# Second buffer for the transposed expert activations, with the PE order inside an expert pair rearranged around it

A Trainium2 kernel in raw Bass, reviewed for correctness before it was run.

## The reference

~~~python
import jax, jax.numpy as jnp
from jax import lax
import numpy as np
D_MODEL = 1024
BATCH = 1
SEQ = 256
DEPTH = 1
MEM_LEN = 256
MOBA_HEAD_DIM = 64
MOBA_HEADS = (D_MODEL // 2) // MOBA_HEAD_DIM
MOBA_WIDTH = MOBA_HEADS * MOBA_HEAD_DIM
MOBA_BLOCK = 256
MOBA_TOPK = 3
MOBA_Q_CHUNK = 16
GDN_HEAD_DIM = 128
GDN_HEADS = (D_MODEL // 2) // GDN_HEAD_DIM
GDN_WIDTH = GDN_HEADS * GDN_HEAD_DIM
GDN_CONV = 4
GDN_CHUNK = 64
MIX_WIDTH = MOBA_WIDTH + GDN_WIDTH
IN_SPLITS = [MOBA_WIDTH, MOBA_WIDTH, MOBA_WIDTH, 3 * GDN_WIDTH, GDN_WIDTH, GDN_HEADS, GDN_HEADS]
IN_PROJ_WIDTH = sum(IN_SPLITS)
XATTN_HEADS = 4
XATTN_HEAD_DIM = 128
XATTN_WIDTH = XATTN_HEADS * XATTN_HEAD_DIM
N_EXPERTS = 32
TOP_K = 4
D_FF_EXPERT = D_MODEL
SWIGLU_LIMIT = 7.0
SWIGLU_ALPHA = 1.702
MOE_BLOCK = 128
RMS_EPS = 1e-6
kernel_name = 'hybrid_moba_gdn_moe_block'
def rms_norm(x, g):
    xf = x.astype(jnp.float32)
    y = xf * lax.rsqrt(jnp.mean(xf * xf, axis=-1, keepdims=True) + RMS_EPS)
    return (y * g.astype(jnp.float32)).astype(x.dtype)
def l2norm(x):
    xf = x.astype(jnp.float32)
    return (xf * lax.rsqrt(jnp.sum(xf * xf, axis=-1, keepdims=True) + RMS_EPS)).astype(x.dtype)
def split_last(t, sizes):
    return jnp.split(t, np.cumsum(sizes)[:-1].tolist(), axis=-1)
def moba_attention(q, k, v):
    B, S, H, d = q.shape
    s_pad = -(-S // MOBA_BLOCK) * MOBA_BLOCK
    pad = ((0, 0), (0, s_pad - S), (0, 0), (0, 0))
    q, k, v = (jnp.pad(t, pad).transpose(0, 2, 1, 3) for t in (q, k, v))
    nb = s_pad // MOBA_BLOCK
    k_sel_n = min(MOBA_TOPK, nb)
    k_blk = k.reshape(B, H, nb, MOBA_BLOCK, d)
    v_blk = v.reshape(B, H, nb, MOBA_BLOCK, d)
    k_mean = jnp.mean(k_blk.astype(jnp.float32), axis=3)
    gate = jnp.einsum('bhsd,bhnd->bhsn', q.astype(jnp.float32), k_mean)
    q_blk = jnp.arange(s_pad) // MOBA_BLOCK
    past = jnp.arange(nb)[None, :] < q_blk[:, None]
    gate = jnp.where(past[None, None], gate, -jnp.inf)
    _, sel_idx = lax.top_k(gate, k_sel_n)
    sel_valid = jnp.arange(k_sel_n)[None, :] < q_blk[:, None]
    scale = d ** -0.5
    b_ix = jnp.arange(B)[:, None, None, None]
    h_ix = jnp.arange(H)[None, :, None, None]
    def chunk_attend(c):
        start = c * MOBA_Q_CHUNK
        q_c = lax.dynamic_slice_in_dim(q, start, MOBA_Q_CHUNK, axis=2)
        sel_c = lax.dynamic_slice_in_dim(sel_idx, start, MOBA_Q_CHUNK, axis=2)
        valid_c = lax.dynamic_slice_in_dim(sel_valid, start, MOBA_Q_CHUNK, axis=0)
        blk = start // MOBA_BLOCK
        k_own = lax.dynamic_index_in_dim(k_blk, blk, axis=2, keepdims=False)
        v_own = lax.dynamic_index_in_dim(v_blk, blk, axis=2, keepdims=False)
        k_g = k_blk[b_ix, h_ix, sel_c]
        v_g = v_blk[b_ix, h_ix, sel_c]
        s_sel = jnp.einsum('bhqd,bhqkjd->bhqkj', q_c, k_g).astype(jnp.float32) * scale
        s_sel = jnp.where(valid_c[None, None, :, :, None], s_sel, -jnp.inf)
        s_sel = s_sel.reshape(B, H, MOBA_Q_CHUNK, k_sel_n * MOBA_BLOCK)
        q_pos = start + jnp.arange(MOBA_Q_CHUNK)
        k_pos = blk * MOBA_BLOCK + jnp.arange(MOBA_BLOCK)
        s_own = jnp.einsum('bhqd,bhjd->bhqj', q_c, k_own).astype(jnp.float32) * scale
        s_own = jnp.where((k_pos[None, :] <= q_pos[:, None])[None, None], s_own, -jnp.inf)
        p = jax.nn.softmax(jnp.concatenate([s_sel, s_own], axis=-1), axis=-1).astype(v.dtype)
        p_sel = p[..., :k_sel_n * MOBA_BLOCK].reshape(B, H, MOBA_Q_CHUNK, k_sel_n, MOBA_BLOCK)
        p_own = p[..., k_sel_n * MOBA_BLOCK:]
        return (jnp.einsum('bhqkj,bhqkjd->bhqd', p_sel, v_g)
                + jnp.einsum('bhqj,bhjd->bhqd', p_own, v_own))
    out = lax.map(chunk_attend, jnp.arange(s_pad // MOBA_Q_CHUNK))
    out = out.transpose(1, 0, 3, 2, 4).reshape(B, s_pad, H, d)
    return out[:, :S]
def causal_short_conv(x, w):
    S = x.shape[1]
    xp = jnp.pad(x, ((0, 0), (GDN_CONV - 1, 0), (0, 0)))
    return sum(w[j] * xp[:, j:j + S] for j in range(GDN_CONV))
def gated_delta_rule(q, k, v, g, beta):
    B, S, H, dk = q.shape
    dv = v.shape[-1]
    out_dtype = v.dtype
    C = GDN_CHUNK
    N = S // C
    f32 = jnp.float32
    def to_chunks(t):
        t = jnp.moveaxis(t.astype(f32), 2, 1)
        return t.reshape(B, H, N, C, *t.shape[3:])
    q, k, v, g, beta = (to_chunks(t) for t in (q, k, v, g, beta))
    q = q * dk ** -0.5
    g = jnp.cumsum(g, axis=-1)
    idx = jnp.arange(C)
    causal = idx[:, None] >= idx[None, :]
    strict = idx[:, None] > idx[None, :]
    decay = jnp.exp(jnp.where(causal, g[..., :, None] - g[..., None, :], -jnp.inf))
    k_beta = k * beta[..., None]
    a_strict = jnp.where(strict, jnp.einsum('bhnid,bhnjd->bhnij', k_beta, k) * decay, 0.0)
    rhs = jnp.concatenate([v * beta[..., None], k_beta * jnp.exp(g)[..., None]], axis=-1)
    uw = lax.linalg.triangular_solve(a_strict + jnp.eye(C, dtype=f32), rhs,
                                     left_side=True, lower=True, unit_diagonal=True)
    u, w = uw[..., :dv], uw[..., dv:]
    qk = jnp.einsum('bhnid,bhnjd->bhnij', q, k) * decay
    g_last = g[..., -1]
    q_dec = q * jnp.exp(g)[..., None]
    k_dec = k * jnp.exp(g_last[..., None] - g)[..., None]
    xs = tuple(jnp.moveaxis(t, 2, 0) for t in (u, w, qk, q_dec, k_dec, g_last))
    def step(state, inp):
        u_n, w_n, qk_n, qd_n, kd_n, gl_n = inp
        v_new = u_n - jnp.einsum('bhck,bhkv->bhcv', w_n, state)
        o_n = (jnp.einsum('bhck,bhkv->bhcv', qd_n, state)
               + jnp.einsum('bhij,bhjv->bhiv', qk_n, v_new))
        state = state * jnp.exp(gl_n)[..., None, None] + jnp.einsum('bhck,bhcv->bhkv', kd_n, v_new)
        return state, o_n
    _, o = lax.scan(step, jnp.zeros((B, H, dk, dv), f32), xs)
    o = o.transpose(1, 0, 3, 2, 4).reshape(B, S, H, dv)
    return o.astype(out_dtype)
def gated_deltanet(qkv, z, b, a, conv_w, A_log, dt_bias, norm_g):
    B, S, _ = qkv.shape
    qkv = jax.nn.silu(causal_short_conv(qkv, conv_w))
    q, k, v = (t.reshape(B, S, GDN_HEADS, GDN_HEAD_DIM) for t in jnp.split(qkv, 3, axis=-1))
    q, k = l2norm(q), l2norm(k)
    beta = jax.nn.sigmoid(b.astype(jnp.float32))
    g = -jnp.exp(A_log.astype(jnp.float32)) * jax.nn.softplus(a.astype(jnp.float32) + dt_bias.astype(jnp.float32))
    o = gated_delta_rule(q, k, v, g, beta)
    o = rms_norm(o, norm_g) * jax.nn.silu(z).reshape(B, S, GDN_HEADS, GDN_HEAD_DIM)
    return o.reshape(B, S, GDN_WIDTH)
def parallel_mixer(h, w_in, conv_w, A_log, dt_bias, gdn_norm_g, moba_norm_g, w_out):
    B, S, _ = h.shape
    proj = h @ w_in
    mq, mk, mv, gqkv, gz, gb, ga = split_last(proj, IN_SPLITS)
    heads = lambda t: t.reshape(B, S, MOBA_HEADS, MOBA_HEAD_DIM)
    o_moba = moba_attention(heads(mq), heads(mk), heads(mv)).reshape(B, S, MOBA_WIDTH)
    o_moba = rms_norm(o_moba, moba_norm_g)
    o_gdn = gated_deltanet(gqkv, gz, gb, ga, conv_w, A_log, dt_bias, gdn_norm_g)
    return jnp.concatenate([o_moba, o_gdn], axis=-1) @ w_out
def memory_cross_attention(h, m, w_q, w_kv, w_o):
    B, S, _ = h.shape
    M = m.shape[1]
    q = (h @ w_q).reshape(B, S, XATTN_HEADS, XATTN_HEAD_DIM)
    k, v = (t.reshape(B, M, XATTN_HEADS, XATTN_HEAD_DIM) for t in jnp.split(m @ w_kv, 2, axis=-1))
    s = jnp.einsum('bshd,bmhd->bhsm', q, k).astype(jnp.float32) * XATTN_HEAD_DIM ** -0.5
    p = jax.nn.softmax(s, axis=-1).astype(v.dtype)
    o = jnp.einsum('bhsm,bmhd->bshd', p, v).reshape(B, S, XATTN_WIDTH)
    return o @ w_o
def moe_ffn(h, router_w, router_b, w_gate_up, b_gate_up, w_down, b_down):
    B, S, D = h.shape
    T = B * S
    hf = h.reshape(T, D)
    logits = (hf @ router_w + router_b).astype(jnp.float32)
    top_logits, top_idx = lax.top_k(logits, TOP_K)
    gates = jax.nn.softmax(top_logits, axis=-1).astype(h.dtype)
    n_rows = T * TOP_K
    flat_e = top_idx.reshape(-1)
    flat_tok = jnp.arange(n_rows, dtype=jnp.int32) // TOP_K
    flat_gate = gates.reshape(-1)
    order = jnp.argsort(flat_e)
    e_sorted = flat_e[order]
    counts = jnp.bincount(flat_e, length=N_EXPERTS)
    padded = (counts + MOE_BLOCK - 1) // MOE_BLOCK * MOE_BLOCK
    group_start = jnp.cumsum(counts) - counts
    padded_end = jnp.cumsum(padded)
    padded_start = padded_end - padded
    dest = padded_start[e_sorted] + (jnp.arange(n_rows) - group_start[e_sorted])
    n_blocks = -(-n_rows // MOE_BLOCK) + N_EXPERTS
    R = n_blocks * MOE_BLOCK
    row_tok = jnp.zeros((R,), jnp.int32).at[dest].set(flat_tok[order])
    row_gate = jnp.zeros((R,), h.dtype).at[dest].set(flat_gate[order])
    block_expert = jnp.minimum(
        jnp.searchsorted(padded_end, jnp.arange(n_blocks) * MOE_BLOCK, side='right'), N_EXPERTS - 1)
    x_rows = hf[row_tok].reshape(n_blocks, MOE_BLOCK, D)
    def expert_block(args):
        xb, e = args
        gu = xb @ w_gate_up[e] + b_gate_up[e]
        gate, up = gu[..., :D_FF_EXPERT], gu[..., D_FF_EXPERT:]
        gate = jnp.minimum(gate, SWIGLU_LIMIT)
        up = jnp.clip(up, -SWIGLU_LIMIT, SWIGLU_LIMIT)
        act = (up + 1.0) * gate * jax.nn.sigmoid(SWIGLU_ALPHA * gate)
        return act @ w_down[e] + b_down[e]
    y_rows = lax.map(expert_block, (x_rows, block_expert))
    y = jnp.zeros_like(hf).at[row_tok].add(y_rows.reshape(R, D) * row_gate[:, None])
    return y.reshape(B, S, D)
def setup_inputs(seed: int = 0) -> dict:
    key = jax.random.key(seed)
    ks = jax.random.split(key, 32)
    f32 = jnp.float32
    nrm = lambda k, shape, s: jax.random.normal(k, shape, f32) * s
    gain = lambda k, n: 1.0 + 0.01 * jax.random.normal(k, (DEPTH, n), f32)
    L = DEPTH
    dt = jnp.exp(jax.random.uniform(ks[6], (L, GDN_HEADS), f32, np.log(1e-3), np.log(1e-1)))
    return {
        'x': nrm(ks[0], (BATCH, SEQ, D_MODEL), 1.0),
        'mem': nrm(ks[1], (BATCH, MEM_LEN, D_MODEL), 1.0),
        'norm_mix_g': gain(ks[2], D_MODEL),
        'w_in': nrm(ks[3], (L, D_MODEL, IN_PROJ_WIDTH), D_MODEL ** -0.5),
        'gdn_conv_w': nrm(ks[4], (L, GDN_CONV, 3 * GDN_WIDTH), GDN_CONV ** -0.5),
        'gdn_A_log': jnp.log(jax.random.uniform(ks[5], (L, GDN_HEADS), f32, 1.0, 16.0)),
        'gdn_dt_bias': dt + jnp.log(-jnp.expm1(-dt)),
        'gdn_norm_g': gain(ks[7], GDN_HEAD_DIM),
        'moba_norm_g': gain(ks[8], MOBA_WIDTH),
        'w_out': nrm(ks[9], (L, MIX_WIDTH, D_MODEL), MIX_WIDTH ** -0.5),
        'norm_xattn_g': gain(ks[10], D_MODEL),
        'norm_mem_g': gain(ks[11], D_MODEL),
        'xattn_w_q': nrm(ks[12], (L, D_MODEL, XATTN_WIDTH), D_MODEL ** -0.5),
        'xattn_w_kv': nrm(ks[13], (L, D_MODEL, 2 * XATTN_WIDTH), D_MODEL ** -0.5),
        'xattn_w_o': nrm(ks[14], (L, XATTN_WIDTH, D_MODEL), XATTN_WIDTH ** -0.5),
        'norm_ffn_g': gain(ks[15], D_MODEL),
        'router_w': nrm(ks[16], (L, D_MODEL, N_EXPERTS), D_MODEL ** -0.5),
        'router_b': nrm(ks[17], (L, N_EXPERTS), 0.01),
        'w_gate_up': nrm(ks[18], (L, N_EXPERTS, D_MODEL, 2 * D_FF_EXPERT), D_MODEL ** -0.5),
        'b_gate_up': nrm(ks[19], (L, N_EXPERTS, 2 * D_FF_EXPERT), 0.01),
        'w_down': nrm(ks[20], (L, N_EXPERTS, D_FF_EXPERT, D_MODEL), D_FF_EXPERT ** -0.5),
        'b_down': nrm(ks[21], (L, N_EXPERTS, D_MODEL), 0.01),
        'final_norm_g': 1.0 + 0.01 * jax.random.normal(ks[22], (D_MODEL,), f32),
    }
def reference(x, mem, norm_mix_g, w_in, gdn_conv_w, gdn_A_log, gdn_dt_bias, gdn_norm_g,
              moba_norm_g, w_out, norm_xattn_g, norm_mem_g, xattn_w_q, xattn_w_kv, xattn_w_o,
              norm_ffn_g, router_w, router_b, w_gate_up, b_gate_up, w_down, b_down, final_norm_g):
    for l in range(DEPTH):
        x = x + parallel_mixer(rms_norm(x, norm_mix_g[l]), w_in[l], gdn_conv_w[l], gdn_A_log[l],
                               gdn_dt_bias[l], gdn_norm_g[l], moba_norm_g[l], w_out[l])
        x = x + memory_cross_attention(rms_norm(x, norm_xattn_g[l]), rms_norm(mem, norm_mem_g[l]),
                                       xattn_w_q[l], xattn_w_kv[l], xattn_w_o[l])
        x = x + moe_ffn(rms_norm(x, norm_ffn_g[l]), router_w[l], router_b[l], w_gate_up[l],
                        b_gate_up[l], w_down[l], b_down[l])
    return rms_norm(x, final_norm_g)
_drawn_inputs = setup_inputs
def setup_inputs(seed=0):
    import zlib
    import numpy as np
    out = dict(_drawn_inputs(seed))
    spreads = {}
    factors = {'gdn_norm_g': 5.091,
     'moba_norm_g': 2.737,
     'norm_xattn_g': 8.0,
     'norm_mem_g': 8.0,
     'b_gate_up': 64.0,
     'b_down': 64.0,
     'final_norm_g': 180.434,
     'norm_ffn_g': 8.0,
     'router_b': 27.005}
    for name, (base, spread) in spreads.items():
        noise = np.random.default_rng([zlib.crc32(name.encode()), seed]).standard_normal(out[name].shape)
        drawn = base * np.exp(spread * noise) if base else spread * noise
        out[name] = __import__('jax').numpy.asarray(drawn.astype(out[name].dtype))
    for name, factor in factors.items():
        out[name] = (out[name] * factor).astype(out[name].dtype)
    return out
~~~

## The kernel before

This version passed the check below.

Parts that the change does not touch are left out, as marked.

~~~python
from contextlib import ExitStack
import numpy as np
import concourse.bass as bass
from concourse import mybir
F32 = mybir.dt.float32
BF16 = mybir.dt.bfloat16
I32 = mybir.dt.int32
U32 = mybir.dt.uint32
ALU = mybir.AluOpType
ACT = mybir.ActivationFunctionType
AX = mybir.AxisListType
P = 128
HALF = 64
D_MODEL = 1024
SEQ = 256
TILES = SEQ // P
KB = D_MODEL // P
GH = 4
MH = 8
MHD = 64
LEVELS = 6
E = 32
TOPK = 4
SLOTS = 64
PASSES = SEQ // SLOTS
PAIRS = E // 2
RING = 6
SLOT = 4096
PAIR_CHUNKS = 12
LONE_PLACES = [6, 7, 8]
TWIN_PLACES = [(1, 2), (3, 4), (5, 0)]
LONE_CHUNKS = {0: 0, 3: 1, 4: 2, 7: 3}
TWIN_CHUNKS = {1: 0, 5: 1, 8: 2, 10: 3}
TURN_PAIRS = 3
TURN_USES = 4
BY_HALVES = 4
TURNS = 3
FIRST_LOADS = [(0, 1), (0, 2), (0, 5), (0, 6), (0, 0), (0, 8), (0, 3), (0, 4), (0, 9), (0, 7), (0, 10), (0, 11),
               (1, 0), (1, 3), (1, 1), (1, 2)]
EPS = 1e-6
NEG = -1.0e30
LIMIT = 7.0
GATHER_BANK, GATED_BANK, GATE_BANK, UP_BANK, ACT_T_BANK, Y_BANK = (0, 5), 6, (1, 3), (2, 4), (0, 5), 6
COMBINE_BANK = {1: 1, 0: 3}
ALPHA = 1.702
W_ORDER = ["gdn_k", "gdn_q", "gdn_v", "mem_k", "moba_v", "moba_q", "moba_k", "gdn_z", "mem_v",
           "out_a", "out_b", "x_q", "x_o"]
PRE = len(W_ORDER)
ROWS = {"mix": 0, "mem": 8, "xattn": 16, "ffn": 24, "moba": 32, "gdn": 36, "conv": 37}
N_ROWS = 37 + 4 * 12
EARLY = [("const_cols", 3), ("x_T0", 0), ("x_T1", 1), ("gdn_k", 2), ("gdn_ba", 3), ("gdn_q", 0), ("mem_T0", 1),
         ("tok_k", 3), ("mem_T1", 2), ("gdn_v", 3), ("tok_q", 1), ("cum_g", 2), ("row_g", 0), ("mem_k", 2),
         ("k_T", 1), ("q_T", 0), ("kk", 1), ("qk", 0), ("tok_v", 3)]
MIDDLE = ["moba_v.0", "swap1", "moba_v.1", "solve_T1", "moba_v.2", "swap2", "moba_v.3", "solve_T2",
# ... lines 55 to 60 left out
LATE = ["mix_out0", "mix_out1", "x_hT0", "x_q0", "x_hT1", "x_q1", "x_score0", "x_score1", "x_probs_T0", "x_pv0",
        "x_out0", "x_probs_T1", "x_pv1", "x_out1", "f_T0", "logits0", "f_T1", "logits1", "slots", "count"]
def lay_out_jobs():
    jobs, chain = list(EARLY), 1
    for name in MIDDLE:
        base, _, quarter = name.partition(".")
        if quarter:
            if quarter == "0":
                jobs.append((base, 3))
        elif base.startswith(("score", "probs_T", "pv")):
            jobs.append((base, 2))
        else:
            jobs.append((base, chain % 2))
            chain += 1
    jobs += [(name, (n + 2) % 4) for n, name in enumerate(LATE)]
# ... lines 76 to 80 left out
JOBS = lay_out_jobs()
def bass_hybrid_block(nc, x, mem, norm_mix_g, w_in, gdn_conv_w, gdn_A_log, gdn_dt_bias, gdn_norm_g,
                      moba_norm_g, w_out, norm_xattn_g, norm_mem_g, xattn_w_q, xattn_w_kv, xattn_w_o,
                      norm_ffn_g, router_w, router_b, w_gate_up, b_gate_up, w_down, b_down, final_norm_g, out):
    with ExitStack() as ctx:
        sems = {}
        def S(name):
            if name not in sems:
                sems[name] = ctx.enter_context(nc.semaphore(name))
            return sems[name]
        ring = ctx.enter_context(nc.sbuf_tensor("ring", [P, RING * SLOT], F32))
        work = ctx.enter_context(nc.sbuf_tensor("work", [P, 27136], F32))
        small = ctx.enter_context(nc.sbuf_tensor("small", [P, 1440], F32))
        def area(at, *dims):
# ... lines 95 to 100 left out
            return v
        X, HT, M1, M2, M3, TOK, ZZ = 0, 2048, 4096, 8192, 10240, 13312, 16384
        QKT, MQ, MK, MV, OM, KM, VM, PP, PT = 17408, 18432, 20480, 21504, 22528, 23552, 24576, 25600, 26368
        x_sb = area(X, TILES, D_MODEL)
        hT = area(HT, KB, SEQ)
        oT = area(HT, KB, SEQ)
        mem_sb = area(M1, TILES, D_MODEL)
        memT = area(M1 + 2048, KB, SEQ)
        a_mat = area(M1, 8, P)
        ba_parts = area(KM, SEQ)
        w_ba = area(PT, KB, 32)
        level_l = area(M1 + 1024, 8, P)
        inv = area(M3, 8, P)
        inv_T = area(TOK, 8, P)
        decay_T = area(MK, 8, P)
        decay = area(OM, 8, P)
        u_sb = area(M1, 8, P)
        w_T = area(M1 + 1024, 8, P)
        square = area(M2, 16, P)
        g_rep = area(M2, 8, P)
        kbg = area(M2, 8, P)
        k_dec = area(M2 + 1024, 8, P)
        xn = area(M3, TILES, D_MODEL)
        conv = area(M3, 12, SEQ)
        k_T = area(M3, 8, P)
        q_T = area(M3 + 1024, 8, P)
        swap = area(M3 + 2048, 8, P)
        state = area(M3 + 2048, 4, P)
        o_tmp = area(M3 + 2560, 4, P)
        tok = area(TOK, 24, P)
        tok_k, tok_q, tok_v = tok[:, 0:8, :], tok[:, 8:16, :], tok[:, 16:24, :]
        o_gdn = tok_q
        rows = area(ZZ, P)
        z_sb = area(ZZ, 8, P)
        qk_T = area(QKT, 8, P)
        mq_T = area(MQ, 4, SEQ)
        mk_T = area(MK, 4, SEQ)
        mv_sb = area(MV, TILES, 512)
        o_moba = area(OM, TILES, 512)
        km_T = area(KM, 4, SEQ)
        vm_sb = area(VM, TILES, 512)
        m_p = area(PP, 2, 384)
        m_pT = area(PT, 2, 384)
        xq_T = area(MK, 4, SEQ)
        x_p = [area(M2, 4, SEQ), area(M2 + 1024, 4, SEQ)]
        x_pT = area(M1, 8, SEQ)
        bias_raw = area(TOK, 3072)
        bias_hi = work[:, MV:MV + 1536].bitcast(BF16)
        bias_mid = work[:, PP:PP + 1536].bitcast(BF16)
        split = [work[:, MQ + 1024 * s:MQ + 1024 * s + 1024].bitcast(BF16).rearrange("p (a b) -> p a b", b=D_MODEL)
                 for s in range(3)]
        remainder = area(M2, TILES, D_MODEL)
        xg_T = [area(M3 + 512 * s, KB, SLOTS) for s in range(2)]
        act_T = area(M3 + 1024, 4, P)
        gate_sb = area(M3 + 1536, 512)
        up_sb = area(M3 + 2048, 512)
        sig_sb = area(M3 + 2560, 512)
        y_sb = area(HT, 2, 512)
        g_T = area(HT + 1024, 2, SEQ)
        pick_gated = area(HT + 1536, TILES, 3 * SLOTS)
        pick = [work[:, HT + 1920 + 64 * s:HT + 1984 + 64 * s].bitcast(BF16).rearrange("p (a b) -> p a b", b=SLOTS)
                for s in range(2)]
        extra = {6: area(TOK, SLOT), 7: area(M1, SLOT), 8: area(MV + 1536, SLOT)}
        final_gain = area(M2, D_MODEL)
        square_junk = area(M2 + D_MODEL, 2, 512)
        half_of = lambda t, h: x_sb[:, t, 512 * h:512 * h + 512]
        at = [0]
        def tiny(n, dt=F32):
            w = n if dt == F32 or dt == I32 or dt == U32 else (n + 1) // 2
            v = small[:, at[0]:at[0] + w]
            at[0] += w
            return v if dt == F32 else v.bitcast(dt)
        ident = tiny(P)
        cols = tiny(N_ROWS)
        tri = tiny(P)
        causal = tiny(384, BF16).rearrange("p (a b) -> p a b", b=P)
        level_mask = tiny(LEVELS * P, BF16).rearrange("p (a b) -> p a b", b=P)
        fold = tiny(32)
        iota_s = tiny(SLOTS)
        ffn_gain = tiny(KB)
        before = tiny(P, BF16)
        ones = tiny(P, BF16)
        ss, rstd = tiny(TILES), tiny(TILES)
        mem_ss, mem_rstd = tiny(TILES), tiny(TILES)
        sum16, r16 = tiny(16), tiny(16)
        half_ss, half_bias = sum16[:, 0:4], sum16[:, 4:6]
        a_log, dt_bias = tiny(GH), tiny(GH)
# ... lines 188 to 218 left out
        def idx_tiles():
            b = M2
            return (work[:, b:b + 128].bitcast(I32), work[:, b + 128:b + 129].bitcast(I32),
                    work[:, b + 256:b + 384].bitcast(I32), work[:, b + 384:b + 390].bitcast(I32),
                    work[:, b + 400:b + 406].bitcast(I32), area(b + 512, P), area(b + 640, 6), area(b + 650, 6))
        ps = ctx.enter_context(nc.psum_tensor("ps", [P, 4096], F32))
        def bank(b):
            return ps[:, 512 * b:512 * b + 512]
        def pair(name):
# ... lines 228 to 269 left out
        def chunk_place(i, c):
            if c in LONE_CHUNKS:
                n = len(LONE_CHUNKS) * i + LONE_CHUNKS[c]
                return LONE_PLACES[n % 3], n // 3, False
            second = c not in TWIN_CHUNKS
            n = len(TWIN_CHUNKS) * i + TWIN_CHUNKS[c - second]
# ... lines 276 to 301 left out
        def _(sp):
# ... lines 303 to 389 left out
            for b in range(4):
                landed = S(f"slot_loaded{s}" if b == 3 else f"piece_loaded{b}")
                sp.dma_start(place(s)[:, D_MODEL * b:D_MODEL * (b + 1)],
                             half_rows(last, 11)[:, D_MODEL * b:D_MODEL * (b + 1)]).then_inc(landed, 16)
            sp.wait_ge(S("count_ready"), 1)
            most = sp.value_load(count_i[0:1, 0:1], min_val=0, max_val=SEQ)
# ... lines 396 to 410 left out
        def _(pool):
# ... lines 412 to 415 left out
            nc.gpsimd.iota(p_row, pattern=[[1, P]], base=0, channel_multiplier=0)
            nc.gpsimd.iota(p_col, pattern=[[0, 1]], base=0, channel_multiplier=1).then_inc(S("indices_ready"), 1)
            nc.gpsimd.memset(w_ba, 0.0).then_inc(S("w_ba_zeroed"), 1)
            own(pool, nc.gpsimd.memset(tri, 1.0), "pool_step")
            own(pool, nc.gpsimd.affine_select(out=tri, in_=tri, compare_op=ALU.is_ge, fill=0.0, base=0,
                                              pattern=[[1, P]], channel_multiplier=-1), "pool_step")
            nc.gpsimd.memset(tri[0:HALF, HALF:P], 0.0).then_inc(S("tri_ready"), 1)
            own(pool, nc.gpsimd.memset(causal, 0.0), "pool_step")
            for b in (0, 2):
# ... lines 425 to 427 left out
            nc.gpsimd.iota(iota_s, pattern=[[1, SLOTS]], base=0, channel_multiplier=0,
                           allow_small_or_imprecise_dtypes=True).then_inc(S("iota_ready"), 1)
            own(pool, nc.gpsimd.memset(before, 1.0), "pool_step")
            nc.gpsimd.affine_select(out=before, in_=before, compare_op=ALU.is_gt, fill=0.0, base=0,
# ... lines 432 to 434 left out
            nc.gpsimd.iota(iota_e, pattern=[[1, E]], base=0, channel_multiplier=0,
                           allow_small_or_imprecise_dtypes=True).then_inc(S("iota_e_ready"), 1)
            pool.wait_ge(S("iota_e_ready"), 1)
            for s in range(3):
                nc.gpsimd.iota(part_no[32 * s:32 * s + 32], pattern=[[0, 1]], base=0, channel_multiplier=1,
                               allow_small_or_imprecise_dtypes=True).then_inc(S("part_no_ready"), 1)
                pool.wait_ge(S("part_no_ready"), s + 1)
        @block.scalar
        def _(act):
# ... lines 444 to 449 left out
            def evacuate(name, dst, src):
                filled(act, name)
                drain_done(nc.scalar.copy(dst, src), name)
            by_tile = lambda v, t: v[:, t:t + 1]
            def load_table(func):
# ... lines 455 to 471 left out
            act.wait_ge(S("ba_parts"), 1)
            nc.scalar.copy(ba_parts, pair("gdn_ba")[:, 0:SEQ]).then_inc(S("ba_parts_moved"), 1)
            silu_conv(0, "gdn_k")
            filled(act, "gdn_ba")
# ... lines 476 to 508 left out
            for name in MIDDLE:
                base = name.partition(".")[0]
                if name.startswith("score"):
                    moba_probs(int(name[-1]))
                elif name.startswith("probs_T"):
                    filled(act, name)
                    drain_done(nc.scalar.copy(m_pT, halves(name)[:, :, 0:384]), name)
                elif name.startswith("swap"):
                    evacuate(name, swap, blocks(name))
                elif name == "moba_v.3":
                    evacuate(base, mv_sb, halves(base))
                elif name == "moba_q.3":
                    evacuate(base, mq_T, pair(base).rearrange("p (b n) -> p b n", n=SEQ))
                elif name == "moba_k.3":
                    evacuate(base, mk_T, pair(base).rearrange("p (b n) -> p b n", n=SEQ))
                elif name == "gdn_z.3":
                    filled(act, base)
                    drain_done(nc.scalar.activation(z_sb, blocks(base), ACT.Silu), base)
                elif name == "u":
                    evacuate("u", u_sb, blocks("u"))
# ... lines 529 to 550 left out
            act.wait_ge(S("bias_loaded"), 96)
            nc.scalar.copy(bias_hi[0:96, :], bias_raw[0:96, :]).then_inc(S("bias_high"), 1)
            for t in range(TILES):
                drained(act, f"mix_out{t}")
                squares(x_sb, xn[:, t, :], ss, t, "x1_squared")
                root(by_tile(rstd, t), "x1_mean", t + 1, "x1_root")
                if t == 0:
                    act.wait_ge(S("bias_rest"), 1)
                    nc.scalar.copy(bias_mid[0:96, :], bias_raw[0:96, :]).then_inc(S("bias_mid"), 1)
                    act.wait_ge(S("bias_mid"), 1)
                    nc.scalar.copy(bias_hi[32:64, :], bias_mid[32:64, :]).then_inc(S("bias_placed"), 1)
                    act.wait_ge(S("bias_rest"), 2)
                    nc.scalar.copy(bias_hi[64:96, :], bias_raw[64:96, :]).then_inc(S("biases_ready"), 1)
            load_table(ACT.Exp)
            for t in range(TILES):
                evacuate(f"x_q{t}", xq_T[:, :, t * P:(t + 1) * P], blocks(f"x_q{t}")[:, 0:4, :])
            for t in range(TILES):
                act.wait_ge(S("x_bias_ready"), t + 1)
                filled(act, f"x_score{t}")
                sc = pair(f"x_score{t}").rearrange("p (b n) -> p b n", n=SEQ)
                for h in range(GH):
                    last = nc.scalar.activation(x_p[t][:, h, :], sc[:, h, :], ACT.Exp,
                                                bias=x_bias[:, 4 * t + h:4 * t + h + 1], scale=P ** -0.5,
                                                accum_out=x_sum[:, 4 * t + h:4 * t + h + 1])
                drain_done(last, f"x_score{t}")
            load_table(ACT.Sqrt)
            for t in range(TILES):
                evacuate(f"x_pv{t}", oT[:, 0:4, t * P:(t + 1) * P], blocks(f"x_pv{t}")[:, 0:4, :])
            def split_high(t):
                act.wait_ge(S("x2_normed"), t + 1)
                nc.scalar.copy(split[0][:, t, :], xn[:, t, :]).then_inc(S("split_high"), 1)
            def split_mid(t):
                act.wait_ge(S("split_rest"), t + 1)
                nc.scalar.copy(split[1][:, t, :], remainder[:, t, :]).then_inc(S("split_mid"), 1)
            def top_exp(t):
                act.wait_ge(S("top_bias_ready"), t + 1)
                nc.scalar.activation(top_e[:, t, 0:TOPK], top8[:, t, 0:TOPK], ACT.Exp, bias=top_bias[:, t:t + 1],
                                     accum_out=top_s[:, t:t + 1]).then_inc(S("top_exp"), 1)
            for t in range(TILES):
                drained(act, f"x_out{t}")
                squares(x_sb, xn[:, t, :], ss, t, "x2_squared")
                root(by_tile(rstd, t), "x2_mean", t + 1, "x2_root")
                if t == 0:
                    split_high(0)
            split_mid(0)
            split_high(1)
            top_exp(0)
            split_mid(1)
            top_exp(1)
            def expert(n, b):
                act.wait_ge(S("gate_clipped"), n)
                nc.scalar.activation(sig_sb, gate_sb, ACT.Sigmoid, scale=ALPHA).then_inc(S("gate_sigmoid"), 1)
                act.wait_ge(S("act_T_filled"), n + 1)
                nc.scalar.copy(act_T, bank(b).rearrange("p (b n) -> p b n", n=P)).then_inc(S("act_T_ready"), 1)
            def move_y(rows, after, name):
                act.wait_ge(S("down_filled"), after)
                nc.scalar.copy(y_sb[rows, 0, :], bank(Y_BANK)[rows]).then_inc(S(name), 1)
            def expert_pairs(base):
                with act.Fori(0, PAIRS - 1) as i:
                    expert(act.snap(base + 2 * i + 1), ACT_T_BANK[0])
                    m = act.snap(base + 2 * i + 2)
                    expert(m, ACT_T_BANK[1])
                    move_y(slice(0, P), m, "y0_ready")
                n, m = act.snap(base + E - 1), act.snap(base + E)
                expert(n, ACT_T_BANK[0])
                expert(m, ACT_T_BANK[1])
                move_y(slice(0, HALF), n, "y_early")
                move_y(slice(HALF, P), m, "y0_ready")
            act.wait_ge(S("split_low"), TILES)
            act.dma_start(final_gain, final_norm_g.partition_broadcast(P)).then_inc(S("final_gain_loaded"), 16)
            act.sem_inc(S("y0_ready"), 1)
            act.wait_ge(S("count_ready"), 1)
            most = act.value_load(count_i[0:1, 0:1], min_val=0, max_val=SEQ)
            expert_pairs(0)
            with act.If(most > SLOTS):
                with act.Fori(1, PASSES) as r:
                    with act.If(most > r * SLOTS):
                        expert_pairs(r * E)
            load_table(ACT.Sqrt)
            def half_squares(t, h, n):
                act.wait_ge(S("x3_half"), n)
                if n > 2:
                    act.wait_ge(S("x3_squared"), n - 2)
                nc.scalar.activation(square_junk[:, h, :], half_of(t, h), ACT.Square,
                                     accum_out=half_ss[:, 2 * t + h:2 * t + h + 1]).then_inc(S("x3_squared"), 1)
            def tile_root(t, n, squared):
                act.wait_ge(S("x3_bias"), n)
                act.wait_ge(S("x3_squared"), squared)
                nc.scalar.activation(by_tile(rstd, t), half_ss[:, 2 * t + 1:2 * t + 2], ACT.Sqrt,
                                     scale=1.0 / D_MODEL, bias=half_bias[:, t:t + 1]).then_inc(S("x3_root"), 1)
            half_squares(1, 0, 1)
            half_squares(1, 1, 2)
            half_squares(0, 0, 3)
            tile_root(1, 1, 2)
            half_squares(0, 1, 4)
            tile_root(0, 2, 4)
        @block.vector
        def _(v):
            def step(ins):
# ... lines 650 to 656 left out
            def tile_mean(t, tag):
                mean(ss[:, t:t + 1], rstd[:, t:t + 1], D_MODEL, f"{tag}_squared", t + 1, f"{tag}_mean")
            def tile_normed(t, tag):
                invert(rstd[:, t:t + 1], f"{tag}_root", t + 1)
# ... lines 661 to 678 left out
            gained_T("x_T1", hT, 1, "mix")
            mean(mem_ss, mem_rstd, D_MODEL, "mem_squared", TILES, "mem_mean")
            invert(mem_rstd, "mem_root")
            normalise(mem_sb, mem_sb, mem_rstd, "memn_ready")
# ... lines 683 to 745 left out
            rg = blocks("row_g")
            nc.vector.tensor_tensor(k_decay[0:HALF].unsqueeze(2), rg[0:HALF, :, HALF - 1:HALF],
                                    g_cum[0:HALF].unsqueeze(2), ALU.subtract)
            nc.vector.tensor_tensor(k_decay[HALF:P].unsqueeze(2), rg[HALF:P, :, P - 1:P],
                                    g_cum[HALF:P].unsqueeze(2), ALU.subtract)
            nc.vector.tensor_copy(e_last.rearrange("p (a b) -> p a b", b=2), rg[:, :, HALF - 1:P:HALF])
            drain_done(nc.vector.tensor_tensor(decay, rg, spread(g_cum, P), ALU.subtract), "row_g")
            drained(v, "row_g")
# ... lines 754 to 1049 left out
            def add_combined(before):
                for k, t in enumerate((1, 0)):
# ... lines 1052 to 1055 left out
                    v.wait_ge(S("combined"), 2 * before + k + 2)
            def pair_of_experts(r, i, before, n, m, last, open_ended=False):
                v.wait_ge(S("gated_T_filled"), before + 1)
                nc.vector.tensor_copy(g_T, bank(GATED_BANK).rearrange("p (a b) -> p a b", b=SEQ)) \
# ... lines 1060 to 1065 left out
                if last:
                    v.wait_ge(S("down_filled"), n)
                    nc.vector.tensor_copy(y_sb[HALF:P, 1, :], bank(Y_BANK + 1)[HALF:P]).then_inc(S("y_early"), 1)
                rows_left = slice(0, HALF) if last else slice(0, P)
                v.wait_ge(S("down_filled"), m)
                nc.vector.tensor_copy(y_sb[rows_left, 1, :], bank(Y_BANK + 1)[rows_left]).then_inc(S("y_ready"), 1)
                if not open_ended:
                    add_combined(before)
# ... lines 1074 to 1078 left out
            def move_slots(r):
                v.wait_ge(S("expert_stepped"), PAIRS * r + PAIRS)
                nc.vector.tensor_scalar(slot_m, slot_m, float(SLOTS), None, ALU.subtract) \
                    .then_inc(S("slots_moved"), 1)
            def expert_pass(r, before_gates, first_one=False):
                first = E * r
                nc.vector.memset(expert_no[0:96], 0.0).then_inc(S("expert_reset"), 1)
# ... lines 1086 to 1136 left out
        def _(pe):
# ... lines 1138 to 1349 left out
            def x_query(t, between):
# ... lines 1351 to 1354 left out
                for b in range(4):
                    for k in range(KB):
                        last = nc.tensor.matmul(blocks(name)[:, b, :], wv[:, k, b * P:(b + 1) * P],
                                                hT[:, k, t * P:(t + 1) * P], start=(k == 0), stop=(k == KB - 1))
                    if b == 2:
# ... lines 1360 to 1376 left out
            def x_pv(t):
# ... lines 1378 to 1380 left out
                for h in range(GH):
                    for mt in range(TILES):
                        last = nc.tensor.matmul(blocks(name)[:, h, :], vm_sb[:, mt, h * P:(h + 1) * P],
                                                x_pT[:, 2 * h + mt, t * P:(t + 1) * P],
                                                start=(mt == 0), stop=(mt == TILES - 1))
                fill_done(last, name)
            def x_out(t, between):
                name = f"x_out{t}"
                wv = weights("x_o").rearrange("p (k n) -> p k n", n=D_MODEL)
                take(pe, name)
                drained(pe, f"x_pv{t}")
                for n in range(2 * GH):
                    half, h = n // GH, n % GH
                    if n in between:
                        between[n](1)
                    last = nc.tensor.matmul(halves(name)[:, half, :], oT[:, h, t * P:(t + 1) * P],
                                            wv[:, h, 512 * half:512 * half + 512],
                                            start=(h == 0), stop=(h == GH - 1))
# ... lines 1399 to 1401 left out
            def router_logits(t):
# ... lines 1403 to 1405 left out
                for k in range(KB):
                    last = nc.tensor.matmul(pair(name)[:, 0:E], hT[:, k, t * P:(t + 1) * P], router_sb[:, k, :],
                                            start=(k == 0), stop=(k == KB - 1))
                fill_done(last, name)
# ... lines 1410 to 1436 left out
            mm(pair("slots")[:, 0:E], before, chosen_b[:, 0, :])
            nc.tensor.matmul(pair("slots")[:, E:2 * E], ones, chosen_b[:, 0, :], start=True, stop=False)
            fill_done(nc.tensor.matmul(pair("slots")[:, E:2 * E], before, chosen_b[:, 1, :],
                                       start=False, stop=True), "slots")
            take(pe, "count")
            for t in range(TILES):
                last = nc.tensor.matmul(pair("count")[:, 0:E], ones, chosen_b[:, t, :],
                                        start=(t == 0), stop=(t == TILES - 1))
            fill_done(last, "count")
# ... lines 1446 to 1448 left out
            def gather(k, n):
                dst = bank(GATHER_BANK[k])
                for b, columns in enumerate([slice(j, 256, 2) for j in range(2)]
                                            + [slice(256 + j, 768, 4) for j in range(4)]
                                            + [slice(768 + j, 1024, 2) for j in range(2)]):
                    for s in range(3):
                        for t in range(TILES):
                            last = nc.tensor.matmul(dst[:, SLOTS * b:SLOTS * b + SLOTS],
                                                    split[s][:, t, columns],
                                                    pick[k][:, t, :],
                                                    start=(s == 0 and t == 0), stop=(s == 2 and t == TILES - 1))
                last.then_inc(S("gather_filled"), 1)
            low, high = slice(0, HALF), slice(HALF, P)
            def chunk_landed(s, loads, turned16):
                if loads is not None:
                    pe.wait_ge(S(f"slot_loaded{s}"), turned16 + 16 * (loads + 1))
                return place(s)
            def quad_columns(v, q):
                part = v[:, D_MODEL * (q // 2):D_MODEL * (q // 2 + 1)].rearrange("p (a h j) -> p h a j", h=2, j=4)
                return part[:, q % 2]
            def gate_up(k, chunk, turned16):
                for q, (b, p) in enumerate(((GATE_BANK[k], low), (GATE_BANK[k], high),
                                            (UP_BANK[k], low), (UP_BANK[k], high))):
                    nc.tensor.matmul(bank(b)[p], choose[0:96, k, :], quad_columns(bias_hi[0:96], q),
                                     start=True, stop=False)
                for c in range(4):
                    s, use = chunk(4 * k + c)
                    w = chunk_landed(s, use, turned16).rearrange("p (k n) -> p k n", n=2 * D_MODEL)
                    for kk in range(2):
                        kb = 2 * c + kk
                        for q, (b, p) in enumerate(((GATE_BANK[k], low), (GATE_BANK[k], high),
                                                    (UP_BANK[k], low), (UP_BANK[k], high))):
                            last = nc.tensor.matmul(bank(b)[p], xg_T[k][:, kb, :], quad_columns(w[:, kk, :], q),
                                                    start=False, stop=(kb == KB - 1))
                    if c < 3:
                        last.then_inc(S(f"slot_free{s}"), 1)
                last.then_inc(S("gate_up_filled"), 1)
                return s
            def gate_up_done(n, s):
                pe.wait_ge(S("gate_up_filled"), n)
                pe.sem_inc(S(f"slot_free{s}"), 1)
            def act_turned(k, n):
                pe.wait_ge(S("act_ready"), n)
                for b in range(4):
                    last = turn("", bank(ACT_T_BANK[k])[:, P * b:P * b + P], up_sb[:, b:512:4])
                last.then_inc(S("act_T_filled"), 1)
            def down_bias(k):
                places = ((0, low), (1, high)) if k == 0 else ((0, high), (1, low))
                for q, (y, p) in enumerate(places):
                    nc.tensor.matmul(bank(Y_BANK + y)[p], choose[0:96, k, :],
                                     bias_hi[0:96, 2048 + 512 * q:2560 + 512 * q], start=True, stop=False)
            def down(k, c, chunk, turned16, pieces=False):
                places = ((0, low), (1, high)) if k == 0 else ((0, high), (1, low))
                s, use = chunk(8 + 2 * k + c)
                if not pieces:
                    chunk_landed(s, use, turned16)
                w = place(s).rearrange("p (k n) -> p k n", n=D_MODEL)
                for b in range(4):
                    if pieces and b < 3:
                        pe.wait_ge(S(f"piece_loaded{b}"), 16)
                    elif pieces:
                        chunk_landed(s, use, turned16)
                    for q, (y, p) in enumerate(places):
                        last = nc.tensor.matmul(bank(Y_BANK + y)[p], act_T[:, b, HALF * c:HALF * c + HALF],
                                                w[:, b, 512 * q:512 * q + 512],
                                                start=False, stop=(c == 1 and b == 3))
                if c == 1:
                    last.then_inc(S("down_filled"), 1)
                else:
                    last.then_inc(S(f"slot_free{s}"), 1)
                return s
            def down_done(n, s):
                pe.wait_ge(S("down_filled"), n)
                pe.sem_inc(S(f"slot_free{s}"), 1)
            def combine(t, q, rows, start, stop):
                return nc.tensor.matmul(bank(COMBINE_BANK[t] + q), g_T[rows, q, P * t:P * t + P], y_sb[rows, q, :],
                                        start=start, stop=stop)
            def pair_of_experts(r, i, before, n, m, chunk, turned16, final=False, pieces=False):
                pe.wait_ge(S("gathered"), E * r + 2 * i + 1)
                pe.wait_ge(S("expert_chosen"), E * r + 2 * i + 2)
                pe.wait_ge(S("combined"), 2 * before + 1)
                s = gate_up(0, chunk, turned16)
                pe.wait_ge(S("gated_picked"), PAIRS * r + i + 1)
                pe.wait_ge(S("y0_ready"), before + 1)
                pe.wait_ge(S("y_ready"), before + 1)
                for o in range(2):
                    for t in range(TILES):
                        last = turn("", bank(GATED_BANK)[:, SEQ * o + P * t:SEQ * o + P * t + P],
                                    pick_gated[:, t, HALF * o:HALF * o + P])
                last.then_inc(S("gated_T_filled"), 1)
                gate_up_done(n, s)
                pe.wait_ge(S("gathered"), E * r + 2 * i + 2)
                s = gate_up(1, chunk, turned16)
                act_turned(0, n)
                gate_up_done(m, s)
                pe.wait_ge(S("gated_T_ready"), before + 1)
                down_bias(0)
                pe.wait_ge(S("act_T_ready"), n)
                down(0, 0, chunk, turned16)
                s = down(0, 1, chunk, turned16)
                act_turned(1, m)
                down_bias(1)
                down_done(n, s)
                pe.wait_ge(S("act_T_ready"), m)
                down(1, 0, chunk, turned16)
                if final:
                    pe.wait_ge(S("y_early"), 2 * r + 2)
                    for t in (1, 0):
                        combine(t, 0, low, True, False)
                        combine(t, 1, high, True, False)
                s = down(1, 1, chunk, turned16, pieces)
                down_done(m, s)
                for t in (1, 0):
                    if t == 1:
                        pe.wait_ge(S("y0_ready"), before + 2)
                    if final:
                        if t == 1:
                            pe.wait_ge(S("y_ready"), before + 2)
                        combine(t, 0, high, False, True)
                        last = combine(t, 1, low, False, True)
                    else:
                        combine(t, 0, slice(0, P), True, True)
                        if t == 1:
                            pe.wait_ge(S("y_ready"), before + 2)
                        last = combine(t, 1, slice(0, P), True, True)
                    last.then_inc(S("combine_filled"), 1)
                if not final:
                    pe.wait_ge(S("picked"), PAIRS * r + i + 2)
                    gather(0, 0)
                    gather(1, 0)
            def begin_pass(r):
                pe.wait_ge(S("picked"), PAIRS * r + 1)
                gather(0, 0)
                gather(1, 0)
            def first_pass():
                begin_pass(0)
                drained(pe, "count")
                pe.wait_ge(S("count_ready"), 1)
                pe.wait_ge(S("biases_ready"), 1)
                for i in range(BY_HALVES):
                    pair_of_experts(0, i, i, 2 * i + 1, 2 * i + 2, lambda c: first_pass_chunk(i, c), 0)
                with pe.Fori(0, TURNS) as rev:
                    turned16 = pe.snap(rev * (16 * TURN_USES))
                    for q in range(BY_HALVES, BY_HALVES + TURN_PAIRS):
                        i = pe.snap(rev * TURN_PAIRS + q)
                        pair_of_experts(0, i, i, pe.snap(2 * i + 1), pe.snap(2 * i + 2),
                                        lambda c: first_pass_chunk(q, c), turned16)
                for i in range(PAIRS - TURN_PAIRS, PAIRS):
                    pair_of_experts(0, i, i, 2 * i + 1, 2 * i + 2, lambda c: first_pass_chunk(i, c), 0,
                                    final=(i == PAIRS - 1), pieces=(i == PAIRS - 1))
            def later_pass(r):
                begin_pass(r)
                done = pe.snap((r - 1) * PAIRS)
                with pe.Fori(0, PAIRS - 1) as i:
                    pair_of_experts(r, i, pe.snap(r * PAIRS + i), pe.snap(r * E + 2 * i + 1),
                                    pe.snap(r * E + 2 * i + 2), later_pass_chunk, pe.snap(done * 32 + 32 * i))
                i = PAIRS - 1
                pair_of_experts(r, i, pe.snap(r * PAIRS + i), pe.snap(r * E + 2 * i + 1), pe.snap(r * E + 2 * i + 2),
                                later_pass_chunk, pe.snap(done * 32 + 32 * i), final=True)
            pe.sem_inc(S("act_T_filled"), 1)
            first_pass()
# ... lines 1610 to 1614 left out
_INS = ["x", "mem", "norm_mix_g", "w_in", "gdn_conv_w", "gdn_A_log", "gdn_dt_bias", "gdn_norm_g", "moba_norm_g",
        "w_out", "norm_xattn_g", "norm_mem_g", "xattn_w_q", "xattn_w_kv", "xattn_w_o", "norm_ffn_g", "router_w",
        "router_b", "w_gate_up", "b_gate_up", "w_down", "b_down", "final_norm_g"]
_OUTS = [((1, SEQ, D_MODEL), "float32")]
def kernel(**inputs):
    import concourse.bacc as bacc
    from concourse.bass_utils import run_bass_kernel_spmd
    nc = bacc.Bacc("TRN2", target_bir_lowering=False, num_devices=1)
    arrays, args = {}, []
    for name in _INS:
        a = np.ascontiguousarray(inputs[name])
        arrays[f"in_{name}"] = a
        args.append(nc.dram_tensor(f"in_{name}", a.shape, mybir.dt.from_np(a.dtype), kind="ExternalInput").ap())
    for i, (shape, dtype) in enumerate(_OUTS):
        args.append(nc.dram_tensor(f"out_{i}", shape, mybir.dt.from_np(np.dtype(dtype)), kind="ExternalOutput").ap())
# ... lines 1630 to 1633 left out
~~~

## The change

The MoE loop handles two experts per trip, and both share one SBUF buffer for the transposed activation. The change gives each expert of the pair its own `act_T` buffer, so PE can transpose the second expert's activation between the two down-projection chunks of the first. ScalarE's copy of that transpose then overlaps the second chunk. In the final pair, the first expert's half of the combine moves from between the second expert's two down chunks to after them.

~~~diff
--- before.py
+++ after.py
@@ -150,9 +150,9 @@
         split = [work[:, MQ + 1024 * s:MQ + 1024 * s + 1024].bitcast(BF16).rearrange("p (a b) -> p a b", b=D_MODEL)
                  for s in range(3)]
         remainder = area(M2, TILES, D_MODEL)
         xg_T = [area(M3 + 512 * s, KB, SLOTS) for s in range(2)]
-        act_T = area(M3 + 1024, 4, P)
+        act_T = [area(M3 + 1024, 4, P), area(M2 + D_MODEL, 4, P)]
         gate_sb = area(M3 + 1536, 512)
         up_sb = area(M3 + 2048, 512)
         sig_sb = area(M3 + 2560, 512)
         y_sb = area(HT, 2, 512)
@@ -596,25 +596,25 @@
             split_high(1)
             top_exp(0)
             split_mid(1)
             top_exp(1)
-            def expert(n, b):
+            def expert(n, k):
                 act.wait_ge(S("gate_clipped"), n)
                 nc.scalar.activation(sig_sb, gate_sb, ACT.Sigmoid, scale=ALPHA).then_inc(S("gate_sigmoid"), 1)
                 act.wait_ge(S("act_T_filled"), n + 1)
-                nc.scalar.copy(act_T, bank(b).rearrange("p (b n) -> p b n", n=P)).then_inc(S("act_T_ready"), 1)
+                nc.scalar.copy(act_T[k], bank(ACT_T_BANK[k]).rearrange("p (b n) -> p b n", n=P)).then_inc(S("act_T_ready"), 1)
             def move_y(rows, after, name):
                 act.wait_ge(S("down_filled"), after)
                 nc.scalar.copy(y_sb[rows, 0, :], bank(Y_BANK)[rows]).then_inc(S(name), 1)
             def expert_pairs(base):
                 with act.Fori(0, PAIRS - 1) as i:
-                    expert(act.snap(base + 2 * i + 1), ACT_T_BANK[0])
+                    expert(act.snap(base + 2 * i + 1), 0)
                     m = act.snap(base + 2 * i + 2)
-                    expert(m, ACT_T_BANK[1])
+                    expert(m, 1)
                     move_y(slice(0, P), m, "y0_ready")
                 n, m = act.snap(base + E - 1), act.snap(base + E)
-                expert(n, ACT_T_BANK[0])
-                expert(m, ACT_T_BANK[1])
+                expert(n, 0)
+                expert(m, 1)
                 move_y(slice(0, HALF), n, "y_early")
                 move_y(slice(HALF, P), m, "y0_ready")
             act.wait_ge(S("split_low"), TILES)
             act.dma_start(final_gain, final_norm_g.partition_broadcast(P)).then_inc(S("final_gain_loaded"), 16)
@@ -1508,9 +1508,9 @@
                         pe.wait_ge(S(f"piece_loaded{b}"), 16)
                     elif pieces:
                         chunk_landed(s, use, turned16)
                     for q, (y, p) in enumerate(places):
-                        last = nc.tensor.matmul(bank(Y_BANK + y)[p], act_T[:, b, HALF * c:HALF * c + HALF],
+                        last = nc.tensor.matmul(bank(Y_BANK + y)[p], act_T[k][:, b, HALF * c:HALF * c + HALF],
                                                 w[:, b, 512 * q:512 * q + 512],
                                                 start=False, stop=(c == 1 and b == 3))
                 if c == 1:
                     last.then_inc(S("down_filled"), 1)
@@ -1544,22 +1544,22 @@
                 pe.wait_ge(S("gated_T_ready"), before + 1)
                 down_bias(0)
                 pe.wait_ge(S("act_T_ready"), n)
                 down(0, 0, chunk, turned16)
+                act_turned(1, m)
                 s = down(0, 1, chunk, turned16)
-                act_turned(1, m)
                 down_bias(1)
                 down_done(n, s)
                 pe.wait_ge(S("act_T_ready"), m)
                 down(1, 0, chunk, turned16)
-                if final:
-                    pe.wait_ge(S("y_early"), 2 * r + 2)
-                    for t in (1, 0):
-                        combine(t, 0, low, True, False)
-                        combine(t, 1, high, True, False)
                 s = down(1, 1, chunk, turned16, pieces)
                 down_done(m, s)
                 for t in (1, 0):
+                    if final:
+                        if t == 1:
+                            pe.wait_ge(S("y_early"), 2 * r + 2)
+                        combine(t, 0, low, True, False)
+                        combine(t, 1, high, True, False)
                     if t == 1:
                         pe.wait_ge(S("y0_ready"), before + 2)
                     if final:
                         if t == 1:
~~~

## The check

The check is the build for the chip, then a run in the instruction-level simulator with its race detector on. The run must end, and the outputs must be finite and agree with the reference within bounds. The ways it can end:

A. it passes
B. a data race: two accesses to the same memory (SBUF, PSUM or DRAM) that nothing orders, a PSUM bank conflict among them
C. a semaphore race: a wait that different increments can meet, or an increment or clear that is not ordered with a wait and can change what the wait sees
D. deadlock or hang: instructions wait on each other for ever, whether the build finds the cycle, the simulator stops, or the run times out
E. NaN or inf turns up in an output or on the way
F. wrong values: finite, but they differ from the reference by more than the check allows
G. a read of memory that was never written or still holds another tile's data, or an access out of bounds
H. the build refuses the kernel: no space, an operand or instruction that the hardware rules do not allow, or a check of the builder such as low-precision accumulation
I. the chip stops the program with an error

## The review, before the run

**Where the new buffer lies.** `area(M2 + D_MODEL, 4, P)` covers columns 9216 to 9727 of `work`. `final_gain` ends at 9216 and `xg_T` starts at M3 = 10240. Ring extras 6, 7 and 8 cover 13312–17407, 4096–8191 and 23040–27135. Two visible names with nearby lifetimes overlap it: `remainder[:, 1, :]` and `square_junk[:, 0, :]`.

- `remainder`: its last readers are `split_mid(1)` on ScalarE and the producer of `split_low`. ScalarE runs `act.wait_ge(S("split_low"), TILES)` before `expert_pairs(0)`, so its first write to `act_T[1]` follows both. Older tenants (`x_p[1]`, `k_dec`, `square`) precede `remainder`.
- `square_junk`: `half_squares(1, 0, 1)` writes it after `x3_half`. ScalarE has also already passed `move_y(slice(HALF, P), m, "y0_ready")`, which waits for `down_filled` at m. That increment sits on the last matmul reading `act_T[1]`.

**Reuse of the buffers across trips.** ScalarE's copy for expert n waits for `act_T_filled` at n + 1; PE seeds one and each `act_turned` adds one.

- The next write of `act_T[0]` (expert n + 2) needs the next pair's `act_turned(0)`, which PE issues after both down chunks of n.
- The next write of `act_T[1]` needs the next pair's `act_turned(1)`, issued after `down(1, 1)`.
- Within a pair, the copy for m may now run during `down(0, 1)`. That matmul reads `act_T[0]` while the copy writes `act_T[1]`. With one buffer this would have been a race.
- `expert(n, 0)`, `expert(m, 1)` and `act_T[k]` in `down` agree on the index.

**PSUM.** `act_turned(1, m)` writes bank 5 while the groups in banks 6 and 7 are open. Clearing accumulation bits is per bank, so those groups survive. Bank 5's gather output was consumed before `gate_up(1)`, by `gathered` at `E * r + 2 * i + 2`. ScalarE reads bank 5 while PE writes 6 and 7. The next `gather(1, 0)` follows PE's wait on `act_T_ready` at m.

**Deadlock.** PE now needs `act_ready` at m before issuing `down(0, 1)`. That needs gate/up of m (already issued), sigmoid m, and `up_sb` freed by `act_turned(0)`. ScalarE reaches sigmoid m after the copy for n, which needs only `act_turned(0)`. A cycle would require VectorE to wait for `down_filled` at n before finishing the activation of m. The visible waits of that kind come after the omitted activation lines. The transpose consumes no weight chunk, and `slot_free` increments keep their order.

**Final combine.** Counts do not change: `y_early` reaches 2r + 2, and `combine_filled` gets two increments per pair. Banks 1 to 4 are free, since `act_ready` at m precedes. Each bank receives start on one half of the rows and stop on the other, in the same arithmetic order as before.

PE's read of `y_sb[low, 0]` can now overlap ScalarE's write of `y_sb[high, 0]`; likewise `y_sb[high, 1]` against VectorE's write of `y_sb[low, 1]`. The partitions are disjoint, so no byte is shared. The unchanged code already lets ScalarE read bank 6 low while PE writes bank 6 high.

**Least trusted place.** For t = 0 the four combines now run with no wait between them. The two into bank 3 come from row halves 0–63 and 64–127, and the same holds for bank 4. The Trainium skill's PSUM page says different row tiles writing one bank and quadrant together can collide on silicon. Here a matmul to the other bank sits between them. All are on one in-order engine, so a race detector working between engines should see nothing.

**Also safe.** Shapes are `[128, 4, 128]` on both sides of the copy. Each buffer is fully written before its `act_T_ready`. Dtypes are unchanged, and no SBUF is added because `work` keeps its size.

Chances: A 88%, B 5%, C 1%, D 2%, E 0.5%, F 2%, G 0.5%, H 0.5%, I 0.5%.

Forecast: A.

## The result

The version failed with a data race.

~~~text
PsumBankConflict: PSUM bank conflict (core 0): PE WRITE(ps) and the earlier PE WRITE(ps) both use PSUM bank 1, partitions 0-31, and nothing orders them: the earlier instruction is PE instruction #4338 and engine PE is only synchronized with PE instructions through #4337. PSUM collision: two Tensor Engine matmuls from different row tiles (stationary operands at SBUF partitions 0 and 64, tiling mode 64x128) write the same PSUM bank quadrant (partitions 0-127 and 0-127) without ordering. The PE array runs different row tiles of one tiling mode concurrently; on trn2 this is NRT error 1004 (PSUM_COLLISION) at 4 or more fp32 columns per matmul and silently wrong sums at 1-2 columns. Order the two with a semaphore wait, or put them on different banks. (neuron-cc's scheduler fences such pairs, in a pass concourse does not run; Tile serializes the accesses to each PSUM bank.)
Prior Instruction I-5514 :  PE Matmult wait:S[y_early]>=2 out=[dt.float32@ps_set+512:[[4096, 128], [1, 512]]] in=[dt.float32@work_set+2048:[[27136, 64], [1, 512]], dt.float32@work_set+3200:[[27136, 64], [1, 128]]] start_tensor_calc=True stop_tensor_calc=False tile_size=(64, 128) tile_position=(0, 0) 
Current Instruction I-5518 :  PE Matmult wait:S[y_ready]>=17 out=[dt.float32@ps_set+512:[[4096, 128], [1, 512]]] in=[dt.float32@work_set+1738752:[[27136, 64], [1, 512]], dt.float32@work_set+1739904:[[27136, 64], [1, 128]]] start_tensor_calc=False stop_tensor_calc=True tile_size=(64, 128) tile_position=(64, 0) 
~~~

## The repair

A later version passed the same check. Against the failing version:

~~~diff
--- before.py
+++ after.py
@@ -1547,36 +1547,29 @@
                 down(0, 0, chunk, turned16)
                 act_turned(1, m)
                 s = down(0, 1, chunk, turned16)
                 down_bias(1)
                 down_done(n, s)
                 pe.wait_ge(S("act_T_ready"), m)
                 down(1, 0, chunk, turned16)
                 s = down(1, 1, chunk, turned16, pieces)
                 down_done(m, s)
+                if final:
+                    pe.wait_ge(S("y_early"), 2 * r + 2)
+                    combine(1, 0, low, True, False)
+                    combine(1, 1, high, True, False).then_inc(S("combine_begun"), 1)
+                    pe.wait_ge(S("combine_begun"), r + 1)
                 for t in (1, 0):
-                    if final:
+                    parts = ((0, high), (1, low)) if final and t == 1 else ((0, slice(0, P)), (1, slice(0, P)))
+                    for q, rows in parts:
                         if t == 1:
-                            pe.wait_ge(S("y_early"), 2 * r + 2)
-                        combine(t, 0, low, True, False)
-                        combine(t, 1, high, True, False)
-                    if t == 1:
-                        pe.wait_ge(S("y0_ready"), before + 2)
-                    if final:
-                        if t == 1:
-                            pe.wait_ge(S("y_ready"), before + 2)
-                        combine(t, 0, high, False, True)
-                        last = combine(t, 1, low, False, True)
-                    else:
-                        combine(t, 0, slice(0, P), True, True)
-                        if t == 1:
-                            pe.wait_ge(S("y_ready"), before + 2)
-                        last = combine(t, 1, slice(0, P), True, True)
+                            pe.wait_ge(S("y_ready" if q else "y0_ready"), before + 2)
+                        last = combine(t, q, rows, not (final and t == 1), True)
                     last.then_inc(S("combine_filled"), 1)
                 if not final:
                     pe.wait_ge(S("picked"), PAIRS * r + i + 2)
                     gather(0, 0)
                     gather(1, 0)
             def begin_pass(r):
                 pe.wait_ge(S("picked"), PAIRS * r + 1)
                 gather(0, 0)
                 gather(1, 0)
~~~

## Why

**The colliding pair.** `combine(t, q, rows, ...)` contracts over `g_T[rows, q, ...]` and `y_sb[rows, q, :]` and writes `bank(COMBINE_BANK[t] + q)`. A half-row slice uses half of the PE array's rows: `low` is the row tile at partition 0, `high` the one at 64. In the final pair each bank receives one `low` and one `high` matmul, and both write all 128 output partitions.

The operands identify the two instructions.

- The prior one reads `work` at offset 2048, which is `HT`, so `y_sb[low, 0, :]`. It also reads 3200 = `HT` + 1024 + 128, so `g_T` with q = 0, t = 1. It writes offset 512, which is bank 1, and waits for `y_early` at 2. This is `combine(1, 0, low, True, False)` with r = 0.
- The current one reads 1738752 = 64 × 27136 + 2048, so `y_sb[high, 0, :]`. It writes the same bank and waits for `y_ready` at 17, which is `before + 2` with `before` = 15. This is `combine(1, 0, high, False, True)`, in the last pair of the first pass.

**What ordered them earlier.** In the passing version the four opening combines stood between `down(1, 0)` and `down(1, 1)`. The last matmul of `down(1, 1)` increments `down_filled`, and `down_done(m, s)` makes PE wait for it. Matmuls complete in issue order, so that wait also covered the opening combines. It looked like weight-slot bookkeeping, but it also separated the two row tiles.

**What the change did.** It moved the opening combines below `down_done(m, s)`. Three waits now surround the t = 1 pair: `y_early`, `y0_ready` and `y_ready`. ScalarE and VectorE post these after `down_filled` at n or m, and the matmul making each of those increments precedes the opening combine. None can show that the combine has finished. The tool's numbers agree: PE is synchronised with itself through #4337, and the prior matmul is #4338.

Issue order is not enough. The Trainium skill's TensorE page says that matmuls on different row tiles run concurrently, although they start and complete in program order.

For t = 1, bank 2 has the same fault with the halves exchanged. For t = 0, banks 3 and 4 get both halves with no wait at all. The tool stopped at the bank 1 conflict, so no run shows these.

**What the repair does.** For t = 1 it keeps the halves. It puts `.then_inc(S("combine_begun"), 1)` on the second opening combine and adds `pe.wait_ge(S("combine_begun"), r + 1)`. The increment comes from a matmul's completion, so it covers the bank 1 and bank 2 openings before either closing half. The count is one per pass, which matches r + 1.

For t = 0 it replaces the halves with one full-row matmul per bank, `slice(0, P)` with start and stop both set. No second row tile then exists in banks 3 and 4. By that point `y_early`, `y0_ready` and `y_ready` have been awaited, so all of `y_sb` is present.

Both parts cure the cause; neither hides it from the checker. Taking `y0_ready` before q = 0 and `y_ready` before q = 1 is a finer wait for data and has nothing to do with the conflict. The non-final path does the same matmuls and waits as before.

The second `act_T` buffer and the earlier `act_turned(1, m)` remain in the version that passed, so neither is at fault.

**Not settled.** No run has the semaphore without the t = 0 merge, or the reverse. The code says both are needed. Whether later passes, which share this path, ran at all is not shown.

## On a chip

It can do harm on a chip: the Trainium skill's PSUM page reports, as measured on trn2, error 1004 when two row tiles of one tiling mode write one bank and quadrant at four or more fp32 columns, and these matmuls write 512. Whether they would overlap in time here is not shown, since for t = 1 the copies behind `y0_ready` and `y_ready` may give the first matmul time to finish, though nothing guarantees it. No chip run is shown.

## The review in hindsight

The review came to the right place and recalled the right hardware rule, then dismissed it: "All are on one in-order engine, so a race detector working between engines should see nothing." It assumed, without support, that the detector ignores two writes by PE, although the rule it had just cited concerns exactly two PE writes.

It also limited the worry to t = 0, where the four combines "run with no wait between them". That treats the waits at t = 1 as ordering. The printed code shows otherwise: `move_y(slice(HALF, P), m, "y0_ready")` and VectorE's `v.wait_ge(S("down_filled"), m)` wait on `down_filled`, whose increment at m precedes the opening combine. The reported conflict is at t = 1.

Checking the final combine, it compared counts and "the same arithmetic order as before". It did not ask which wait used to lie between the two halves of a bank. Following the moved lines past `down_done(m, s)`, with its `pe.wait_ge(S("down_filled"), n)`, would have shown that the wait by PE on its own work that used to lie between the two halves no longer covered them. B was given 5 per cent.

## What to carry to other kernels

A wait on another engine's semaphore helps only if that increment depends on the first matmul or on a matmul issued after it. When code moves across a wait, list everything the wait used to cover, including what its name does not mention.
